# A change to a kernel

A Trainium2 kernel in Tile for eight cores. Each change is traced through the code before it is run; then its result is given, and at the end why.

## The inputs

From the reference program:

~~~python
D_MODEL = 1024
BATCH = 1
SEQ = 1024
DEPTH = 1
GRID_W = 64
D_MIX = D_MODEL
D_CONV = D_MIX // 2
D_ATTN = D_MIX - D_CONV
HEAD_DIM = 64
N_HEADS = D_ATTN // HEAD_DIM
CONV_WIDTH = 31
NA_ROWS = 8
NA_COLS = 16
D_FF = -(-8 * D_MODEL // (3 * 256)) * 256
D_IN = 2 * D_CONV + 3 * D_ATTN
EPS = 1e-6
kernel_name = "hybrid_conformer_conv_neighbourhood_attn_block"
_drawn_inputs = setup_float32
def setup_float32(seed: int = 0) -> dict:
    key = jax.random.key(0)
    ks = jax.random.split(key, 16)
    f32 = jnp.float32
    n = lambda k, shape, s: (jax.random.normal(k, shape, f32) * s).astype(f32)
    return {
        "x": n(ks[0], (BATCH, SEQ, D_MODEL), 1.0),
        "norm1_g": 1.0 + n(ks[1], (DEPTH, D_MODEL), 0.02),
        "w_in": n(ks[2], (DEPTH, D_MODEL, D_IN), D_MODEL ** -0.5),
        "q_norm_g": 1.0 + n(ks[3], (DEPTH, HEAD_DIM), 0.02),
        "k_norm_g": 1.0 + n(ks[4], (DEPTH, HEAD_DIM), 0.02),
        "rpb": n(ks[5], (DEPTH, N_HEADS, 2 * NA_ROWS - 1, 2 * NA_COLS - 1), 0.1),
        "dw_kernel": n(ks[6], (DEPTH, CONV_WIDTH, D_CONV), CONV_WIDTH ** -0.5),
        "dw_bias": n(ks[7], (DEPTH, D_CONV), 0.02),
        "conv_ln_g": 1.0 + n(ks[8], (DEPTH, D_CONV), 0.02),
        "conv_ln_b": n(ks[9], (DEPTH, D_CONV), 0.02),
        "w_out": n(ks[10], (DEPTH, D_MIX, D_MODEL), D_MIX ** -0.5),
        "norm2_g": 1.0 + n(ks[11], (DEPTH, D_MODEL), 0.02),
        "w_gate": n(ks[12], (DEPTH, D_MODEL, D_FF), D_MODEL ** -0.5),
        "w_up": n(ks[13], (DEPTH, D_MODEL, D_FF), D_MODEL ** -0.5),
        "w_down": n(ks[14], (DEPTH, D_FF, D_MODEL), D_FF ** -0.5),
    }
def setup_float32(seed=0):
    import zlib
    import numpy as np
    out = dict(_drawn_inputs(seed))
    spreads = {}
    factors = {'norm1_g': 5.151,
     'q_norm_g': 8.0,
     'k_norm_g': 8.0,
     'rpb': 5.783,
     'dw_bias': 11.391,
     'conv_ln_g': 19.796,
     'conv_ln_b': 19.197,
     'norm2_g': 4.093}
    for name, (base, spread) in spreads.items():
        noise = np.random.default_rng([zlib.crc32(name.encode()), seed]).standard_normal(out[name].shape)
        drawn = base * np.exp(spread * noise) if base else spread * noise
        out[name] = __import__('jax').numpy.asarray(drawn.astype(out[name].dtype))
    for name, factor in factors.items():
        out[name] = (out[name] * factor).astype(out[name].dtype)
    return out
def setup_inputs():
    return {k: jnp.asarray(v).astype(jnp.bfloat16) for k, v in setup_float32(0).items()}
~~~

## The kernel

This version passes the check below.

~~~python
import re
import ml_dtypes
import numpy as np
import concourse.bass as bass
from concourse import mybir
from concourse.libnrt import (
    PhysicalAddress,
    get_dma_mask_from_physical,
    logical_to_physical_core_id,
)
G = [list(range(8))]
BF = mybir.dt.bfloat16
F32 = mybir.dt.float32
ACT = mybir.ActivationFunctionType
ALU = mybir.AluOpType
AX = mybir.AxisListType
POOL = mybir.EngineType.Pool
SP = mybir.EngineType.SP
AE = mybir.EngineType.Activation
EPS = 1e-6
NEG = -1e30
def input_shard_spec():
    every = ("core_a", "core_b", "hbm")
    return {
        "rpb": (None, every, None, None),
        "dw_kernel": (None, None, every),
        "dw_bias": (None, every),
        "w_gate": (None, None, "hbm"),
        "w_up": (None, None, "hbm"),
        "w_down": (None, None, "hbm"),
    }
def phys(arm, r):
    lg = arm.logical
    return logical_to_physical_core_id(lg - lg % 8 + r, arm.node_id_4 & 1, trn_type="TRN2")
def route(arm, r):
    dst = phys(arm, r)
    pa = PhysicalAddress.from_phys(dst, node_id=arm.node_id_4)
    return dict(
        pid=pa.pnc,
        routing_id=arm.pa.rid,
        dma_engine_mask=get_dma_mask_from_physical(arm.pa.phys, dst),
    )
def n_inc(arm, src, dst):
    return bin(get_dma_mask_from_physical(phys(arm, src), phys(arm, dst))).count("1")
def bc(ap, dims):
    return bass.AP(tensor=ap.tensor, offset=ap.offset, ap=[list(ap.ap[0])] + [list(d) for d in dims])
ORDER = (
    "zag1a:P zqk1a:P zag0a:P zag1b:P zqk1b:P tg1:A U1:D zag0b:P qsq1:A pss1:P tg0:A zqk0a:P loadL:A U0:D "
    "zqk0b:P Ln1:A cv1_0:P qsq0:A cv1_1:P Ex1:A pss0:P Ln0:A k1:D cv1_2:P cv1_3:P Ex0:A q1:D cv0_0:P k0:D "
    "s7:P s6:P co1:A cv0_1:P sb7:D s4:P cv0_2:P p7:A sb6:D cv0_3:P q0:D p6:A s2:P rd7:D n7:P sb4:D xi0:P "
    "co0:A s5:P s1:P rd6:D T7:P sb2:D bc:P xi3:P p4:A s0:P sb5:D s3:P n6:P sb0:D zv0_0:P zv0_1:P p2:A "
    "sb3:D zv0_2:P zv0_3:P p5:A rd4:D rd2:D n2:P pb7:D on0:A T6:P pm:P sb1:D p0:A zv1_0:P zv1_1:P zv1_2:P "
    "n4:P rd5:D xc:D T4:P p1:A xq:D n5:P zv1_3:P pvv:P rd0:D p3:A pb4:D T2:P n0:P rd1:D T5:P on1:A lnv:D "
    "n1:D lnr:P rd3:D T0:P pb2:D v7:P loadS:A pb5:D T1:P pln:P n3:P pb0:D pb1:D v5:P yc0:D v0:P T3:P "
    "pb6:A yc1:D v1:P pb3:A v2:P yt0:D v6:P si0:A v4:P v3:P yt1:D sa1:A xi1:P sa0:D xi2:P xc01_1:P si1:A "
    "xc01_0:P xc01_3:P xc23_0:P ba:P xc23_3:P xc23_2:P xc01_2:P xc23_1:P xa0:P x2_0:A xa2:P x2_2:A xa1:P "
    "tr0:P h2_0:D xa3:P x2_1:A tr2:P h2_2:D tr1:P gu0:P h2_1:D x2_3:D gu2:P tr3:P h2_3:D gu1:P gu3:P "
).split()
BANKS = (
    "zag0:2 zqk0:3 qss0:0 pc0:0 zv0:0 po0:3 zag1:0 zqk1:1 qss1:0 pc1:2 zv1:2 po1:2 s0:7 pT0:3 s1:5 pT1:5 "
    "s2:3 pT2:0 s3:3 pT3:1 s4:2 pT4:5 s5:1 pT5:1 s6:4 pT6:7 s7:1 pT7:2 pm:3 pvv:3 pln:0 px0:4 ph0:4 px1:1 "
    "ph1:1 px2:0 ph2:0 px3:6 ph3:6 gu0:4 gu1:3 gu2:2 pw:4 pp:5 pb:4 xT0:6 xT1:7 pR2:1 gu3:0 gu4:4 gu5:3 "
    "gu6:2 gu7:0 gu8:4 gu9:3 gu10:2 pd0:5 pd1:6 pd2:5 pd3:6 pd4:5 "
).split()
def constants():
    ident = np.eye(128, dtype=np.float32)
    p = np.arange(128)
    jbig = (p[:, None] + np.arange(248)[None, :] == 183).astype(np.float32)
    blk = (p[:, None] // 64 == p[None, :] // 64).astype(np.float32)
    i2 = (p[:, None] % 64 == np.arange(64)[None, :]).astype(np.float32)
    qr, qc = p // 8, p % 8
    st = np.clip(qr - 4, 0, 8)
    kr = np.arange(16)
    row = np.where((kr[None] >= st[:, None]) & (kr[None] < st[:, None] + 8), 0.0, NEG)
    u = np.arange(24)
    col = np.where((u[None] >= qc[:, None]) & (u[None] <= qc[:, None] + 15), 0.0, NEG)
    rest = np.concatenate([jbig, blk, i2, row, col], axis=1).astype(np.float32)
    return ident.astype(ml_dtypes.bfloat16), rest.astype(ml_dtypes.bfloat16)
def kernel(tc, ins, outs):
    nc = tc.nc
    x, w_in, out = ins["x"][0], ins["w_in"][0], outs[0][0]
    c_ident, c_rest = constants()
    d_ident = nc.inline_tensor(c_ident, name="c_ident")
    d_rest = nc.inline_tensor(c_rest, name="c_rest")
    bank_of = dict(kv.split(":") for kv in BANKS)
    with tc.sbuf_pool(name="sb", bufs=1) as sb, tc.psum_pool(name="ps", bufs=1) as ps, \
            tc.sbuf_pool(name="wk", bufs=2) as wk:
        def T(shape, dt, name):
            return sb.tile(shape, dt, name=name)
        def PS(shape, dt, name):
            return ps.tile(shape, dt, name=name, tag="b" + bank_of[name])
        ident = T([128, 128], BF, "ident")
        rest = T([128, 248 + 128 + 64 + 16 + 24], BF, "rest")
        jbig, blk1 = rest[:, 0:248], rest[:, 248:376]
        i2, rowm, colm = rest[:, 376:440], rest[:, 440:456], rest[:, 456:480]
        xown = T([128, 1024], BF, "xown")
        xt = T([128, 1024], BF, "xt")
        win = T([128, 8, 5, 64], BF, "win")
        prg = T([8, 128], BF, "prg")
        prm = T([53, 128], BF, "prm")
        f2 = T([128, 24], BF, "f2")
        wo = T([128, 8, 1024], BF, "wo")
        wg = T([128, 8, 1408], BF, "wg")
        wu = T([128, 8, 1408], BF, "wu")
        wd = T([128, 22, 512], BF, "wd")
        ho = T([128, 2, 512], BF, "ho")
        hT = [T([128, 8, 512], BF, f"hT{i}") for i in range(2)]
        mixc = T([128, 4, 128], BF, "mixc")
        mixa = T([128, 4, 128], BF, "mixa")
        x2res = T([128, 2, 512], BF, "x2res")
        h2o = T([128, 8, 128], BF, "h2o")
        h2p = T([128, 8, 128], BF, "h2p")
        rp2 = T([128, 128], F32, "rp2")
        act = T([128, 11, 256], BF, "act")
        actp = T([128, 11, 256], BF, "actp")
        fin = T([128, 8, 1024], BF, "fin")
        ACTP = [(0, 4), (4, 8), (8, 11)]
        with tc.collective(
            replica_groups=G,
            shared_outs=[hT[0][:], hT[1][:], mixc[:], mixa[:], x2res[:], h2p[:], rp2[:], actp[:], fin[:]],
            sems=13,
        ) as cc:
            s_c, s_a, s_h, s_x, s_r = cc.sems[0:5]
            s_act = cc.sems[5:8]
            s_f = cc.sems[8:11]
            s_z = cc.sems[11:13]
            wiv = w_in.rearrange("(k p) (g n) -> p k g n", p=128, g=5)
            def ld(o, i):
                return nc.sync.dma_start(out=o, in_=i)
            def ldw(g):
                ld(win[:, :, g, :], wiv[:, :, g, bass.ds(pid * 64, 64)])
            xv = x.rearrange("(r cb c) d -> cb r c d", r=16, cb=8)
            for arm in tc.SwitchCoreId([SP], n=128):
                ld(xt[:], xv[arm.logical % 8])
            nc.scalar.dma_start(out=ident[:], in_=d_ident[:, :])
            nc.scalar.dma_start(out=prg[:], in_=ins["norm1_g"][0].rearrange("(k p) -> k p", p=128))
            nc.scalar.preload_act_table_set("natural_log_exp_and_others")
            pid = nc.sync.partition_id()
            for g in range(4):
                ldw(g)
            par = nc.sync.snap(pid % 2)
            opar = nc.sync.snap(1 - par)
            nc.vector.memset(prm[:], 0.0)
            nc.vector.memset(f2[:], 0.0)
            def ldq(o, i):
                return nc.gpsimd.dma_start(out=o, in_=i)
            rp = ins["rpb"][0, 0]
            ldq(prm[2 + 2:2 + 33, 0:64], ins["dw_kernel"][0])
            ldq(prm[2 + 1:2 + 32, 64:128], ins["dw_kernel"][0])
            ldq(rest[:], d_rest[:, :])
            ldq(f2[0:120, :], bass.AP(tensor=rp.tensor, offset=rp.offset, ap=[[31, 15], [1, 8], [1, 24]]))
            for h in range(2):
                ldq(prm[0:1, 64 * h:64 * h + 64], ins["q_norm_g" if h == 0 else "k_norm_g"][:, :])
            for h in range(2):
                ld(prm[1:2, 64 * h:64 * h + 64], ins["dw_bias"][:, :])
            ld(prm[36:44, :], ins["norm2_g"][0].rearrange("(k p) -> k p", p=128))
            for i, nm in enumerate(("conv_ln_g", "conv_ln_b")):
                ld(prm[44 + 4 * i:48 + 4 * i, :], ins[nm][0].rearrange("(r a p) -> a r p", r=8, a=4))
            wov = ins["w_out"][0].rearrange("(h r a p) n -> h a r p n", h=2, r=8, a=4)
            def ld_wo():
                nc.gpsimd.memset(win[0:1, 0, 4, 0:2], 0.0)
                nc.gpsimd.memset(wo[0:1, :, 0:2], 0.0)
                ldw(4)
                for h in range(2):
                    for a in range(4):
                        ld(wo[:, 4 * h + a, :], wov[h, a])
                ld(xown[:], x.rearrange("(p c) d -> c p d", c=8)[bass.ds(pid, 1)].squeeze(0))
            gv = ins["w_gate"][0].rearrange("(k p) n -> p k n", p=128)
            uv = ins["w_up"][0].rearrange("(k p) n -> p k n", p=128)
            FFC = [(0, 256), (256, 640), (640, 1024), (1024, 1408)]
            def ld_ff(c):
                lo, hi = FFC[c]
                ld(wg[:, :, lo:hi], gv[:, :, lo:hi])
                ld(wu[:, :, lo:hi], uv[:, :, lo:hi])
            def ld_ff_after(c):
                lo = FFC[c][0]
                nc.gpsimd.memset(wg[0:1, 0, lo:lo + 2], 0.0)
                nc.gpsimd.memset(wu[0:1, 0, lo:lo + 2], 0.0)
                ld_ff(c)
            epsb = T([128, 1], F32, "epsb")
            nc.vector.memset(epsb[:], EPS)
            identf = T([128, 128], F32, "identf")
            mhalf = T([128, 1], F32, "mhalf")
            nc.vector.memset(mhalf[:], -0.5)
            avg = T([128, 128], BF, "avg")
            nc.vector.memset(avg[:], 1.0 / 512)
            ones_v = T([128, 8, 128], BF, "ones_v")
            nc.vector.memset(ones_v[:, :, 64:128], 1.0)
            qT = T([128, 1024], BF, "qT")
            kT = T([128, 1024], BF, "kT")
            nc.vector.memset(qT[64:128, :], 0.0)
            nc.vector.memset(kT[64:128, :], 0.0)
            U = T([128, 528], BF, "U")
            nc.vector.memset(U[:, 0:8], 0.0)
            nc.vector.memset(U[:, 520:528], 0.0)
            gcol = T([128, 8], F32, "gcol")
            pcol = T([128, 53], F32, "pcol")
            ssq = T([128, 2], F32, "ssq")
            rx = T([128, 1], F32, "rx")
            gq = T([128, 1], F32, "gq")
            gk = T([128, 1], F32, "gk")
            M = T([128, 17, 2, 64], BF, "M")
            kp = T([128, 34], BF, "kp")
            bedge = T([128, 3, 128], BF, "bedge")
            bint = T([128, 3, 128], BF, "bint")
            def z_mm(pz, g, h, kh):
                for kk in range(4):
                    hv = hT[kh][:, :, 128 * kk:128 * kk + 128]
                    if g == 0:
                        rhs = hv.rearrange("p b (r c) -> p r b c", r=16)[:, 8 * h:8 * h + 8]
                        dst = pz[:].rearrange("p (r b c) -> p r b c", r=8, b=8)
                    else:
                        rhs = hv[:, 4 * h:4 * h + 4]
                        dst = pz[:].rearrange("p (a b) -> p a b", a=4)
                    nc.tensor.matmul(
                        dst, lhsT=win[:, 4 * kh + kk, g:g + 2, :].rearrange("p a b -> p (a b)"), rhs=rhs,
                        start=(kh == 0 and kk == 0), stop=(kh == 1 and kk == 3))
            tile = {}
            def psum(name, shape, dt=F32):
                if name not in tile:
                    tile[name] = PS(shape, dt, name)
                return tile[name]
            srca = T([64, 8, 128], BF, "srca")
            srcc = T([64, 8, 128], BF, "srcc")
            xc = T([128, 4, 128], BF, "xc")
            xq = T([128, 4, 128], BF, "xq")
            yc = T([128, 4, 128], F32, "yc")
            cs = T([128, 4, 128], BF, "cs")
            lnv = T([128, 1], F32, "lnv")
            lnr = T([128, 1], F32, "lnr")
            x2 = T([128, 1024], BF, "x2")
            def W(shape, dt, name, tag, bufs):
                if name not in tile:
                    tile[name] = wk.tile(shape, dt, name=name, tag=tag, bufs=bufs)
                return tile[name]
            def copy(eng, dst, src):
                if eng == "A":
                    nc.scalar.activation(dst, src, ACT.Copy)
                else:
                    nc.vector.tensor_copy(out=dst, in_=src)
            def op_zag(i, e, part):
                z_mm(psum(f"zag{i}", [128, 512]), 0, i, part)
            def op_zqk(i, e, part):
                z_mm(psum(f"zqk{i}", [128, 512]), 2, i, part)
            def op_tg(i, e):
                nc.scalar.activation(W([64, 512], F32, f"tg{i}", "tg", 2)[:], tile[f"zag{i}"][64:128, :], ACT.Tanh, scale=0.5)
            def op_U(i, e):
                tv = tile[f"tg{i}"][:].rearrange("p (m t) -> p t m", t=2)
                av = tile[f"zag{i}"][0:64, :].rearrange("p (m t) -> p t m", t=2)
                for t in range(2):
                    nc.vector.scalar_tensor_tensor(U[64 * t:64 * t + 64, 8 + 256 * i:264 + 256 * i], tv[:, t], 1.0,
                                                   av[:, t], ALU.add, ALU.mult)
            def op_loadL(i, e):
                nc.scalar.preload_act_table_set("natural_log_exp_and_others")
            def op_loadS(i, e):
                nc.scalar.preload_act_table_set("silu_and_others")
            def op_qsq(i, e):
                nc.scalar.activation(W([128, 512], BF, f"qsq{i}", "qsq", 2)[:], tile[f"zqk{i}"][:], ACT.Square)
            def op_pss(i, e):
                nc.tensor.matmul(psum(f"qss{i}", [128, 512])[:], lhsT=blk1, rhs=tile[f"qsq{i}"][:], start=True, stop=True)
            def op_Ln(i, e):
                nc.scalar.activation(W([128, 512], F32, f"qR{i}", "f512", 2)[:], tile[f"qss{i}"][:], ACT.Ln,
                                     scale=1.0 / 64, bias=epsb[:])
            def op_Ex(i, e):
                nc.scalar.activation(tile[f"qR{i}"][:], tile[f"qR{i}"][:], ACT.Exp, scale=-0.5)
            def qk_ap(i, dst, g, lo):
                nc.vector.scalar_tensor_tensor(dst[0:64, 512 * i:512 * i + 512], tile[f"zqk{i}"][lo:lo + 64, :],
                                               g[lo:lo + 64, :], tile[f"qR{i}"][lo:lo + 64, :], ALU.mult, ALU.mult)
            def op_q(i, e):
                qk_ap(i, qT, gq, 0)
            def op_k(i, e):
                qk_ap(i, kT, gk, 64)
            def op_zv(i, e, j):
                pv = psum(f"zv{i}", [128, 4, 64])
                for k in range(8):
                    nc.tensor.matmul(pv[:, j, :], lhsT=hT[k // 4][:, 4 * i + j, 128 * (k % 4):128 * (k % 4) + 128],
                                     rhs=win[:, k, 4, :], start=(k == 0), stop=(k == 7))
            def op_on(i, e):
                copy(e, ones_v[:, 4 * i:4 * i + 4, 0:64], tile[f"zv{i}"][:])
            TAPS = (0, 5, 9, 13, 17)
            def op_cv(i, e, c):
                pc = psum(f"pc{i}", [128, 256])
                for d in range(TAPS[c], TAPS[c + 1]):
                    nc.tensor.matmul(pc[:], lhsT=M[:, d].rearrange("p a b -> p (a b)"),
                                     rhs=U[:, d + 256 * i:d + 256 * i + 256], start=(d == 0), stop=(d == 16))
            def op_co(i, e):
                for t in range(2):
                    nc.scalar.activation(
                        srcc[:].rearrange("p (c t) m -> p t m c", t=2)[:, t, 64 * i:64 * i + 64],
                        tile[f"pc{i}"][64 * t:64 * t + 64, :].rearrange("p (m c) -> p m c", c=4),
                        ACT.Identity, bias=pcol[64 * t:64 * t + 64, 1:2])
            def send(dst, src, sem):
                inc = cc.remote_dma_broadcast_einops(
                    dst[:], src[:], remote_sem=sem, rearrange="R (a p) S t -> S (R p) a t", sizes=dict(a=4, p=16))
                cc.wait_inc(sem, inc, acquire=[dst[:]])
            def op_bc(i, e):
                send(mixc, srcc, s_c)
                ld_ff_after(1)
            def op_ba(i, e):
                send(mixa, srca, s_a)
                ld_ff_after(2)
            def keys(j):
                lo, hi = max(j - 1, 0), min(j + 2, 8)
                return lo, hi - lo
            def op_s(j, e):
                lo, n = keys(j)
                nc.tensor.matmul(psum(f"s{j}", [128, 384])[:, 0:128 * n], lhsT=qT[:, 128 * j:128 * j + 128],
                                 rhs=kT[:, 128 * lo:128 * (lo + n)], start=True, stop=True)
            SBUFS = 3 * [("sbias", 3)] + 2 * [("tg", 2)] + 2 * [("f512", 2)] + [("sbias", 3)]
            sb_done = []
            def op_sb(j, e):
                lo, n = keys(j)
                bt = bint[:] if 0 < j < 7 else (bedge[:, 1:3] if j == 0 else bedge[:, 0:2])
                nc.vector.tensor_tensor_reduce(
                    W([128, 384], F32, f"sb{j}", *SBUFS[len(sb_done)])[:, 0:128 * n], tile[f"s{j}"][:, 0:128 * n],
                    bt.rearrange("p a b -> p (a b)"), scale=-1.0, scalar=3e38, op0=ALU.add, op1=ALU.min,
                    accum_out=W([128, 1], F32, f"nm{j}", "nm", 8)[:])
                sb_done.append(j)
            def op_p(j, e):
                n = 128 * keys(j)[1]
                nc.scalar.activation(W([128, 384], BF, f"p{j}", "p", 8)[:, 0:n], tile[f"sb{j}"][:, 0:n], ACT.Exp,
                                     bias=tile[f"nm{j}"][:], scale=-1.0, accum_out=W([128, 1], F32, f"den{j}", "den", 8)[:])
            def op_rd(j, e):
                nc.vector.reciprocal(W([128, 1], F32, f"rd{j}", "rd", 8)[:], tile[f"den{j}"][:])
            def op_n(j, e):
                pv = tile[f"p{j}"][:, 0:128 * keys(j)[1]]
                (nc.gpsimd if e == "P" else nc.vector).tensor_scalar(pv, pv, tile[f"rd{j}"][:], 1.0, ALU.mult, ALU.mult)
            def op_T(j, e):
                pt = psum(f"pT{j}", [128, 3, 128], BF)
                for b in range(keys(j)[1]):
                    nc.tensor.transpose(pt[:, b, :], tile[f"p{j}"][:, 128 * b:128 * b + 128], ident[:])
            def op_pb(j, e):
                n = keys(j)[1]
                copy(e, W([128, 3, 128], BF, f"ptb{j}", "ptb", 6)[:, 0:n], tile[f"pT{j}"][:, 0:n])
            def op_v(j, e):
                lo, n = keys(j)
                po = psum(f"po{j // 4}", [128, 4, 128])
                for b in range(n):
                    nc.tensor.matmul(po[:, j % 4, :], lhsT=ones_v[:, lo + b, :], rhs=tile[f"ptb{j}"][:, b, :],
                                     start=(b == 0), stop=(b == n - 1))
            def op_sa(i, e):
                copy(e, srca[:].rearrange("p c (r b) -> p b r c", b=8)[:, 4 * i:4 * i + 4],
                     tile[f"po{i}"][0:64].rearrange("p b (r c) -> p b r c", c=8))
            def op_pm(i, e):
                pm = psum("pm", [128, 128])
                for a in range(4):
                    nc.tensor.matmul(pm[:], lhsT=avg[:], rhs=mixc[:, a, :], start=(a == 0), stop=(a == 3))
            def op_xc(i, e):
                nc.vector.tensor_tensor(xc[:], mixc[:], bc(tile["pm"][:], [(0, 4), (1, 128)]), ALU.subtract)
            def op_xq(i, e):
                nc.vector.tensor_tensor(xq[:], xc[:], xc[:], ALU.mult)
            def op_pvv(i, e):
                pvv = psum("pvv", [128, 1])
                for a in range(4):
                    nc.tensor.matmul(pvv[:], lhsT=xq[:, a, :], rhs=avg[:, 0:1], start=(a == 0), stop=(a == 3))
            def op_lnv(i, e):
                nc.vector.tensor_scalar(lnv[:], tile["pvv"][:], EPS, None, ALU.add)
            def op_lnr(i, e):
                nc.gpsimd.tensor_tensor(lnr[:], lnv[:], mhalf[:], ALU.pow)
            def op_pln(i, e):
                nc.tensor.matmul(psum("pln", [128, 128])[:], lhsT=bc(lnr[:], [(0, 128)]), rhs=identf[:], start=True, stop=True)
            def op_yc(i, e):
                hs = slice(2 * i, 2 * i + 2)
                nc.vector.tensor_tensor(yc[:, hs], xc[:, hs], bc(tile["pln"][:], [(0, 2), (1, 128)]), ALU.mult)
            def op_yt(i, e):
                for a in range(2 * i, 2 * i + 2):
                    nc.vector.tensor_scalar(yc[:, a], yc[:, a], pcol[:, 44 + a:45 + a], pcol[:, 48 + a:49 + a],
                                            ALU.mult, ALU.add)
            def op_si(i, e):
                hs = slice(2 * i, 2 * i + 2)
                nc.scalar.activation(cs[:, hs], yc[:, hs], ACT.Silu)
            def op_xi(q, e):
                nc.tensor.matmul(psum(f"px{q}", [128, 256])[:], lhsT=ident[:], rhs=xown[:, 256 * q:256 * q + 256],
                                 start=True, stop=False)
            done_w = {q: 0 for q in range(4)}
            def wout(q, cols):
                for c in cols:
                    done_w[q] += 1
                    nc.tensor.matmul(tile[f"px{q}"][:], lhsT=cs[:, c, :] if c < 4 else mixa[:, c - 4, :],
                                     rhs=wo[:, c, 256 * q:256 * q + 256], start=False, stop=(done_w[q] == 8))
            def op_xc01_(q, e):
                wout(q, (0, 1))
            def op_xc23_(q, e):
                wout(q, (2, 3))
            def op_xa(q, e):
                wout(q, (4, 5, 6, 7))
            def op_x2_(q, e):
                copy(e, x2[:, 256 * q:256 * q + 256], tile[f"px{q}"][:])
            def op_tr(q, e):
                ph = psum(f"ph{q}", [128, 2, 128], BF)
                for k in range(2):
                    nc.tensor.transpose(ph[:, k, :], x2[:, 256 * q + 128 * k:256 * q + 128 * k + 128], ident[:])
            def op_h2_(q, e):
                nc.vector.tensor_tensor(h2o[:, 2 * q:2 * q + 2], tile[f"ph{q}"][:],
                                        bc(pcol[:, 36 + 2 * q:38 + 2 * q], [(1, 2), (0, 128)]), ALU.mult)
            gu_done = []
            def up(b, s, hh, ks=range(8), first=True, last=True):
                pgu = psum(f"gu{b}", [128, 2, 2, 128])
                whole = first and last
                for w, wt in enumerate((wg, wu)):
                    for k in ks:
                        nc.tensor.matmul(pgu[:, w, s, :], lhsT=wt[:, k, 128 * b:128 * b + 128], rhs=hh[:, k, :],
                                         start=(first and k == ks[0] and (whole or w == 0)),
                                         stop=(last and k == ks[-1] and (whole or w == 1)))
            def op_gu(q, e):
                for b in range(3):
                    up(b, 0, h2o, range(2 * q, 2 * q + 2), first=not gu_done, last=len(gu_done) == 3)
                gu_done.append(q)
            def win_scale(eng, g0, g1):
                for k in range(8):
                    eng.tensor_scalar(win[:, k, g0:g1], win[:, k, g0:g1], gcol[:, k:k + 1], 1.0, ALU.mult, ALU.mult)
            ENG = mybir.EngineType
            OPS = {k: v for k, v in locals().items() if k.startswith("op_")}
            with tc.manual_schedule(engines={ENG.PE, ENG.Activation, ENG.DVE, ENG.Pool, ENG.SP}):
                pw = PS([128, 128], F32, "pw")
                def warm(n):
                    for _ in range(n):
                        nc.tensor.matmul(pw[:], lhsT=avg[:], rhs=avg[:], start=True, stop=True)
                warm(22)
                pp = PS([128, 64], BF, "pp")
                xs = T([128, 1024], BF, "xs")
                nc.scalar.activation(xs[:, 0:512], xt[:, 0:512], ACT.Square, accum_out=ssq[:, 0:1])
                nc.vector.scalar_tensor_tensor(xs[:, 512:1024], xt[:, 512:1024], 1.0, xt[:, 512:1024],
                                               ALU.mult, ALU.mult, accum_out=ssq[:, 1:2])
                nc.vector.tensor_scalar(ssq[:, 1:2], ssq[:, 1:2], 1.0 / 1024, EPS, ALU.mult, ALU.add)
                nc.scalar.activation(rx[:], ssq[:, 0:1], ACT.Ln, bias=ssq[:, 1:2], scale=1.0 / 1024)
                nc.scalar.activation(rx[:], rx[:], ACT.Exp, scale=-0.5)
                nc.scalar.preload_act_table_set("exp_and_others")
                nc.tensor.transpose(pp[:, 56:64], prg[:, :], ident[0:8, 0:8])
                nc.vector.tensor_copy(out=gcol[:], in_=pp[:, 56:64])
                warm(14)
                for i in range(2):
                    nc.vector.tensor_scalar(xs[:, 512 * i:512 * i + 512], xt[:, 512 * i:512 * i + 512], rx[:], 1.0,
                                            ALU.mult, ALU.mult)
                for i in range(2):
                    pt = PS([128, 4, 128], BF, f"xT{i}")
                    for k in range(4):
                        nc.tensor.transpose(pt[:, k, :], xs[:, 512 * i + 128 * k:512 * i + 128 * k + 128], ident[:])
                    nc.vector.tensor_copy(out=ho[:, i, :], in_=pt[:].rearrange("p a b -> p (a b)"))
                    inc = cc.remote_dma_broadcast_einops(hT[i][:], ho[:, i, :], remote_sem=s_z[i], repeat="R p f -> S p R f")
                    cc.wait_inc(s_z[i], inc, acquire=[hT[i][:]])
                ld_wo()
                ld_ff(0)
                win_scale(nc.vector, 0, 2)
                win_scale(nc.vector, 2, 4)
                warm(40)
                nc.tensor.transpose(pp[:, 0:53], prm[:, :], ident[0:53, 0:53])
                nc.vector.tensor_copy(out=pcol[:], in_=pp[:, 0:53])
                nc.vector.tensor_scalar(gq[:], pcol[:, 0:1], 0.125, None, ALU.mult)
                nc.vector.tensor_copy(out=gk[:], in_=pcol[:, 0:1])
                nc.gpsimd.tensor_scalar(kp[:], pcol[:, 2:36], 0.5, 1.0, ALU.mult, ALU.mult)
                for t in range(2):
                    kv = kp[:].rearrange("p (d t) -> p d t", t=2)[:, :, 1 - t]
                    nc.gpsimd.tensor_tensor(
                        M[:, :, t, :], bc(i2, [(0, 17), (1, 64)]),
                        bc(kv, [(2, 17), (0, 64)]), ALU.mult)
                win_scale(nc.gpsimd, 4, 5)
                nc.gpsimd.tensor_copy(out=identf[:], in_=ident[:])
                warm(8)
                pb = PS([128, 16, 24], F32, "pb")
                for kr in range(16):
                    nc.tensor.matmul(pb[:, kr, :], lhsT=jbig[:, 120 - 8 * kr:248 - 8 * kr], rhs=f2[:], start=True, stop=True)
                for b in range(3):
                    nc.vector.tensor_tensor(
                        bedge[:, b, :].rearrange("p (r c) -> p r c", r=16),
                        pb[:, :, 8 * b:8 * b + 8], bc(rowm, [(1, 16), (0, 8)]), ALU.add)
                for b in range(3):
                    nc.vector.tensor_tensor(
                        bint[:, b, :].rearrange("p (r c) -> p r c", r=16),
                        bedge[:, b, :].rearrange("p (r c) -> p r c", r=16),
                        bc(colm[:, 8 * b:8 * b + 8], [(0, 16), (1, 8)]), ALU.add)
                for entry in ORDER:
                    m = re.fullmatch(r"([A-Za-z]+(?:2_|01_|23_)?)(\d*)(a|b|_\d)?:(.)", entry)
                    name, idx, part, eng = m.groups()
                    args = () if part is None else ({"a": 0, "b": 1}.get(part, None) if part in "ab" else int(part[1:]),)
                    OPS["op_" + name](int(idx) if idx else None, eng, *args)
                dv = ins["w_down"][0].rearrange("(h k p) n -> h p k n", h=2, p=128)
                ssq2 = T([128, 2], F32, "ssq2")
                def sq2(i):
                    sq = wk.tile([128, 512], BF, name=f"x2sq{i}", tag="qsq")
                    nc.scalar.activation(sq[:], x2[:, 512 * i:512 * i + 512], ACT.Square, accum_out=ssq2[:, i:i + 1])
                sq2(0)
                sq2(1)
                ss = T([128, 1], F32, "ss")
                nc.vector.tensor_tensor(ss[:], ssq2[:, 0:1], ssq2[:, 1:2], ALU.add)
                r2l = T([128, 1], F32, "r2l")
                nc.vector.tensor_scalar(r2l[:], ss[:], 1.0 / 1024, EPS, ALU.mult, ALU.add)
                r2 = T([128, 1], BF, "r2")
                nc.gpsimd.tensor_tensor(r2[:], r2l[:], mhalf[:], ALU.pow)
                RR = T([128, 256], F32, "RR")
                for arm in tc.SwitchCoreId([POOL], n=128):
                    me = arm.logical % 8
                    p_, o_ = me & 1, me ^ 1
                    cc.remote_dma(h2p[:], h2o[:], remote_sem=s_h, **route(arm, o_))
                    cc.remote_dma(x2res[:, 0, :], x2[:, 512 * p_:512 * p_ + 512], remote_sem=s_x, **route(arm, me))
                    cc.remote_dma(x2res[:, 1, :], x2[:, 512 - 512 * p_:1024 - 512 * p_], remote_sem=s_x, **route(arm, o_))
                cc.wait_inc(s_h, 16, acquire=[h2p[:]])
                cc.wait_inc(s_x, 32, acquire=[x2res[:]])
                pR2 = PS([128, 128], F32, "pR2")
                nc.tensor.matmul(pR2[:], lhsT=bc(r2[:], [(0, 128)]), rhs=ident[:], start=True, stop=True)
                nc.scalar.activation(RR[:, 0:128], pR2[:], ACT.Copy)
                for arm in tc.SwitchCoreId([POOL], n=128):
                    me = arm.logical % 8
                    cc.remote_dma(rp2[:], RR[:, 0:128], remote_sem=s_r, **route(arm, me ^ 1))
                cc.wait_inc(s_r, 16, acquire=[rp2[:]])
                ld_ff_after(3)
                nc.gpsimd.memset(wd[0:1, 0, 0:2], 0.0)
                nc.gpsimd.memset(wd[0:1, 11, 0:2], 0.0)
                ld(wd[:, 0:11, :], dv[bass.ds(par, 1)].squeeze(0))
                ld(wd[:, 11:22, :], dv[bass.ds(opar, 1)].squeeze(0))
                up(3, 0, h2o)
                nc.vector.tensor_copy(out=RR[:, 128:256], in_=rp2[:])
                def act_block(b):
                    gr = wk.tile([128, 256], F32, name=f"gr{b}", tag="gr")
                    nc.vector.tensor_tensor(gr[:], tile[f"gu{b}"][:, 0].rearrange("p a b -> p (a b)"), RR[:], ALU.mult)
                    nc.scalar.activation(gr[:], gr[:], ACT.Silu)
                    ur = wk.tile([128, 256], F32, name=f"ur{b}", tag="ur")
                    nc.vector.tensor_tensor(ur[:], tile[f"gu{b}"][:, 1].rearrange("p a b -> p (a b)"), RR[:], ALU.mult)
                    nc.vector.tensor_tensor(act[:, b, :], ur[:], gr[:], ALU.mult)
                for ci, (b0, b1) in enumerate(ACTP):
                    for b in range(b0, b1):
                        if f"gu{b}" not in tile:
                            up(b, 0, h2o)
                        up(b, 1, h2p)
                        act_block(b)
                    for arm in tc.SwitchCoreId([POOL], n=128):
                        me = arm.logical % 8
                        cc.remote_dma(actp[:, b0:b1, :], act[:, b0:b1, :], remote_sem=s_act[ci], **route(arm, me ^ 1))
                    cc.wait_inc(s_act[ci], 16, acquire=[actp[:, b0:b1, :]])
                res = T([128, 2, 512], BF, "res")
                ov = out.rearrange("(p j) d -> p j d", j=8)
                for f, (s, c0, c1) in enumerate(((0, 0, 512), (1, 0, 256), (1, 256, 512))):
                    pd = PS([128, c1 - c0], F32, f"pd{f}")
                    for b in range(22):
                        src = act[:, b, 128 * s:128 * s + 128] if b < 11 else actp[:, b - 11, 128 - 128 * s:256 - 128 * s]
                        nc.tensor.matmul(pd[:], lhsT=src, rhs=wd[:, b, c0:c1], start=(b == 0), stop=(b == 21))
                    nc.vector.tensor_tensor(res[:, s, c0:c1], pd[:], x2res[:, s, c0:c1], ALU.add)
                    for arm in tc.SwitchCoreId([POOL, SP], n=128):
                        me = arm.logical % 8
                        o = 512 * (me & 1)
                        if me != 0:
                            cc.remote_dma(fin[:, me ^ s, o + c0:o + c1], res[:, s, c0:c1],
                                          remote_sem=s_f[f], **route(arm, 0))
                        else:
                            nc.sync.dma_start(out=ov[:, s, c0:c1], in_=res[:, s, c0:c1])
                            view = [fin[:, r ^ s, 512 * (r & 1) + c0:512 * (r & 1) + c1] for r in range(1, 8)]
                            cc.wait_inc(s_f[f], sum(n_inc(arm, r, 0) for r in range(1, 8)), acquire=view)
                            for js, cl in ((slice(2 + s, 8, 2), 0), (slice(1 - s, 8, 2), 512)):
                                nc.sync.dma_start(out=ov[:, js, cl + c0:cl + c1], in_=fin[:, js, cl + c0:cl + c1])
~~~

## The check

Each version is built for the chip and then run in the instruction-level simulator with its race detector on. The run must end, and the outputs must be finite and agree with the reference within bounds. A version can fail by a data race, a semaphore race, a deadlock, NaN or inf, wrong values, a read of memory that it has not written, or a refusal by the build. The simulator fills memory that was never written with NaN and refuses most reads of bytes that still belong to an earlier tile. Tile gives a tile its slot at its first write; tiles of one tag take their slots in the order in which the code first writes them, while other ready work may be reordered; a deadlock over slots is found when the kernel is built.

## Change 1, to the kernel above

~~~diff
--- before.py
+++ after.py
@@ -45,22 +45,23 @@
 def bc(ap, dims):
     return bass.AP(tensor=ap.tensor, offset=ap.offset, ap=[list(ap.ap[0])] + [list(d) for d in dims])
 ORDER = (
-    "zag1a:P zqk1a:P zag0a:P zag1b:P zqk1b:P tg1:A U1:D zag0b:P qsq1:A pss1:P tg0:A zqk0a:P loadL:A U0:D "
-    "zqk0b:P Ln1:A cv1_0:P qsq0:A cv1_1:P Ex1:A pss0:P Ln0:A k1:D cv1_2:P cv1_3:P Ex0:A q1:D cv0_0:P k0:D "
-    "s7:P s6:P co1:A cv0_1:P sb7:D s4:P cv0_2:P p7:A sb6:D cv0_3:P q0:D p6:A s2:P rd7:D n7:P sb4:D xi0:P "
-    "co0:A s5:P s1:P rd6:D T7:P sb2:D bc:P xi3:P p4:A s0:P sb5:D s3:P n6:P sb0:D zv0_0:P zv0_1:P p2:A "
-    "sb3:D zv0_2:P zv0_3:P p5:A rd4:D rd2:D n2:P pb7:D on0:A T6:P pm:P sb1:D p0:A zv1_0:P zv1_1:P zv1_2:P "
-    "n4:P rd5:D xc:D T4:P p1:A xq:D n5:P zv1_3:P pvv:P rd0:D p3:A pb4:D T2:P n0:P rd1:D T5:P on1:A lnv:D "
-    "n1:D lnr:P rd3:D T0:P pb2:D v7:P loadS:A pb5:D T1:P pln:P n3:P pb0:D pb1:D v5:P yc0:D v0:P T3:P "
-    "pb6:A yc1:D v1:P pb3:A v2:P yt0:D v6:P si0:A v4:P v3:P yt1:D sa1:A xi1:P sa0:D xi2:P xc01_1:P si1:A "
-    "xc01_0:P xc01_3:P xc23_0:P ba:P xc23_3:P xc23_2:P xc01_2:P xc23_1:P xa0:P x2_0:A xa2:P x2_2:A xa1:P "
-    "tr0:P h2_0:D xa3:P x2_1:A tr2:P h2_2:D tr1:P gu0:P h2_1:D x2_3:D gu2:P tr3:P h2_3:D gu1:P gu3:P "
+    "zqk1_0:P zag1_0:P zag0_0:P zqk1_1:P zag0_1:P zag1_1:P zag0_2:P zqk1_2:P zag1_2:P zqk1_3:P zag0_3:P "
+    "qsq1:A tg0:A zag1_3:P pss1:P tg1:A U0:D zqk0_0:P loadL:A zqk0_1:P U1:D zqk0_2:P zqk0_3:P Ln1:A "
+    "cv0_0:P Ex1:A cv1_0:P qsq0:A q1:D cv1_1:P k1:D pss0:P cv1_2:P Ln0:A s7:P sb7:D s6:P Ex0:A s5:P "
+    "cv1_3:P sb6:D p7:A cv0_1:P co1:A sb5:D cv0_2:P cv0_3:P rd7:D n7:P k0:D p6:A co0:A T7:P s4:P q0:D "
+    "s1:P rd6:D n6:P sb4:D s0:P s3:P pb7:A sb1:D p4:A xi2:P bc:P s2:P sb0:D xi1:P T6:P p1:A sb3:D zv0_0:P "
+    "zv0_1:P rd4:D zv0_2:P zv0_3:P n4:P p0:A pb6:D sb2:D pm:P rd0:D p3:A n0:P zv1_0:P T4:P rd1:D xc:D "
+    "p5:A n1:P zv1_1:P zv1_2:P rd3:D zv1_3:P xq:D p2:A rd5:D n3:P T0:P n5:D pvv:P T1:P lnv:D pb0:D on1:A "
+    "T5:P pb1:D on0:A lnr:P T3:P v0:P loadS:A rd2:D pb4:D v1:P n2:P pln:P pb5:D pb3:D v6:P v5:P yc1:D "
+    "T2:P pb2:A v7:P yc0:D v4:P yt1:D xi0:P si1:A sa1:D xi3:P v3:P v2:P sa0:A xc23_0:P yt0:D xc23_1:P "
+    "si0:A xc23_3:P xc23_2:P xc01_3:P ba:P xc01_2:P xc01_0:P xc01_1:P xa1:P xa3:P x2_1:A xa2:P x2_3:A "
+    "tr1:P x2_2:A h2_1:D xa0:P tr3:P tr2:P gu1:P x2_0:A h2_2:D gu2:P h2_3:D tr0:P gu3:P h2_0:D gu0:P "
 ).split()
 BANKS = (
-    "zag0:2 zqk0:3 qss0:0 pc0:0 zv0:0 po0:3 zag1:0 zqk1:1 qss1:0 pc1:2 zv1:2 po1:2 s0:7 pT0:3 s1:5 pT1:5 "
-    "s2:3 pT2:0 s3:3 pT3:1 s4:2 pT4:5 s5:1 pT5:1 s6:4 pT6:7 s7:1 pT7:2 pm:3 pvv:3 pln:0 px0:4 ph0:4 px1:1 "
-    "ph1:1 px2:0 ph2:0 px3:6 ph3:6 gu0:4 gu1:3 gu2:2 pw:4 pp:5 pb:4 xT0:6 xT1:7 pR2:1 gu3:0 gu4:4 gu5:3 "
-    "gu6:2 gu7:0 gu8:4 gu9:3 gu10:2 pd0:5 pd1:6 pd2:5 pd3:6 pd4:5 "
+    "zag0:2 zqk0:4 qss0:2 pc0:1 zv0:4 po0:4 zag1:1 zqk1:0 qss1:3 pc1:3 zv1:0 po1:6 s0:5 pT0:2 s1:4 pT1:7 "
+    "s2:6 pT2:0 s3:0 pT3:0 s4:6 pT4:6 s5:6 pT5:5 s6:5 pT6:2 s7:0 pT7:3 pm:2 pvv:5 pln:7 px0:5 ph0:2 px1:3 "
+    "ph1:3 px2:1 ph2:1 px3:2 ph3:2 gu0:3 gu1:4 gu2:6 pw:3 pp:5 pb:6 xT0:6 xT1:7 pR2:1 gu3:0 gu4:3 gu5:4 "
+    "gu6:6 gu7:0 gu8:3 gu9:4 gu10:6 pd0:2 pd1:5 pd2:2 pd3:5 pd4:2 "
 ).split()
 def constants():
     ident = np.eye(128, dtype=np.float32)
@@ -103,8 +104,8 @@
         wg = T([128, 8, 1408], BF, "wg")
         wu = T([128, 8, 1408], BF, "wu")
         wd = T([128, 22, 512], BF, "wd")
-        ho = T([128, 2, 512], BF, "ho")
-        hT = [T([128, 8, 512], BF, f"hT{i}") for i in range(2)]
+        ho = T([128, 4, 256], BF, "ho")
+        hT = [T([128, 8, 256], BF, f"hT{i}") for i in range(4)]
         mixc = T([128, 4, 128], BF, "mixc")
         mixa = T([128, 4, 128], BF, "mixa")
         x2res = T([128, 2, 512], BF, "x2res")
@@ -117,13 +118,13 @@
         ACTP = [(0, 4), (4, 8), (8, 11)]
         with tc.collective(
             replica_groups=G,
-            shared_outs=[hT[0][:], hT[1][:], mixc[:], mixa[:], x2res[:], h2p[:], rp2[:], actp[:], fin[:]],
-            sems=13,
+            shared_outs=[hT[0][:], hT[1][:], hT[2][:], hT[3][:], mixc[:], mixa[:], x2res[:], h2p[:], rp2[:], actp[:], fin[:]],
+            sems=15,
         ) as cc:
             s_c, s_a, s_h, s_x, s_r = cc.sems[0:5]
             s_act = cc.sems[5:8]
             s_f = cc.sems[8:11]
-            s_z = cc.sems[11:13]
+            s_z = cc.sems[11:15]
             wiv = w_in.rearrange("(k p) (g n) -> p k g n", p=128, g=5)
             def ld(o, i):
                 return nc.sync.dma_start(out=o, in_=i)
@@ -203,9 +204,9 @@
             kp = T([128, 34], BF, "kp")
             bedge = T([128, 3, 128], BF, "bedge")
             bint = T([128, 3, 128], BF, "bint")
-            def z_mm(pz, g, h, kh):
-                for kk in range(4):
-                    hv = hT[kh][:, :, 128 * kk:128 * kk + 128]
+            def z_mm(pz, g, h, kq):
+                for kk in range(2):
+                    hv = hT[kq][:, :, 128 * kk:128 * kk + 128]
                     if g == 0:
                         rhs = hv.rearrange("p b (r c) -> p r b c", r=16)[:, 8 * h:8 * h + 8]
                         dst = pz[:].rearrange("p (r b c) -> p r b c", r=8, b=8)
@@ -213,8 +214,8 @@
                         rhs = hv[:, 4 * h:4 * h + 4]
                         dst = pz[:].rearrange("p (a b) -> p a b", a=4)
                     nc.tensor.matmul(
-                        dst, lhsT=win[:, 4 * kh + kk, g:g + 2, :].rearrange("p a b -> p (a b)"), rhs=rhs,
-                        start=(kh == 0 and kk == 0), stop=(kh == 1 and kk == 3))
+                        dst, lhsT=win[:, 2 * kq + kk, g:g + 2, :].rearrange("p a b -> p (a b)"), rhs=rhs,
+                        start=(kq == 0 and kk == 0), stop=(kq == 3 and kk == 1))
             tile = {}
             def psum(name, shape, dt=F32):
                 if name not in tile:
@@ -273,7 +274,7 @@
             def op_zv(i, e, j):
                 pv = psum(f"zv{i}", [128, 4, 64])
                 for k in range(8):
-                    nc.tensor.matmul(pv[:, j, :], lhsT=hT[k // 4][:, 4 * i + j, 128 * (k % 4):128 * (k % 4) + 128],
+                    nc.tensor.matmul(pv[:, j, :], lhsT=hT[k // 2][:, 4 * i + j, 128 * (k % 2):128 * (k % 2) + 128],
                                      rhs=win[:, k, 4, :], start=(k == 0), stop=(k == 7))
             def op_on(i, e):
                 copy(e, ones_v[:, 4 * i:4 * i + 4, 0:64], tile[f"zv{i}"][:])
@@ -406,8 +407,8 @@
                 for b in range(3):
                     up(b, 0, h2o, range(2 * q, 2 * q + 2), first=not gu_done, last=len(gu_done) == 3)
                 gu_done.append(q)
-            def win_scale(eng, g0, g1):
-                for k in range(8):
+            def win_scale(eng, g0, g1, k0=0, k1=8):
+                for k in range(k0, k1):
                     eng.tensor_scalar(win[:, k, g0:g1], win[:, k, g0:g1], gcol[:, k:k + 1], 1.0, ALU.mult, ALU.mult)
             ENG = mybir.EngineType
             OPS = {k: v for k, v in locals().items() if k.startswith("op_")}
@@ -429,25 +430,29 @@
                 nc.tensor.transpose(pp[:, 56:64], prg[:, :], ident[0:8, 0:8])
                 nc.vector.tensor_copy(out=gcol[:], in_=pp[:, 56:64])
                 warm(14)
-                for i in range(2):
-                    nc.vector.tensor_scalar(xs[:, 512 * i:512 * i + 512], xt[:, 512 * i:512 * i + 512], rx[:], 1.0,
-                                            ALU.mult, ALU.mult)
-                for i in range(2):
-                    pt = PS([128, 4, 128], BF, f"xT{i}")
-                    for k in range(4):
-                        nc.tensor.transpose(pt[:, k, :], xs[:, 512 * i + 128 * k:512 * i + 128 * k + 128], ident[:])
-                    nc.vector.tensor_copy(out=ho[:, i, :], in_=pt[:].rearrange("p a b -> p (a b)"))
+                for lo, hi in ((0, 256), (256, 512), (512, 1024)):
+                    nc.vector.tensor_scalar(xs[:, lo:hi], xt[:, lo:hi], rx[:], 1.0, ALU.mult, ALU.mult)
+                xT = [PS([128, 4, 128], BF, f"xT{i}") for i in range(2)]
+                for k in range(8):
+                    nc.tensor.transpose(xT[k // 4][:, k % 4, :], xs[:, 128 * k:128 * k + 128], ident[:])
+                for i in range(4):
+                    nc.vector.tensor_copy(out=ho[:, i, :], in_=xT[i // 2][:, 2 * (i % 2):2 * (i % 2) + 2].rearrange("p a b -> p (a b)"))
                     inc = cc.remote_dma_broadcast_einops(hT[i][:], ho[:, i, :], remote_sem=s_z[i], repeat="R p f -> S p R f")
                     cc.wait_inc(s_z[i], inc, acquire=[hT[i][:]])
                 ld_wo()
                 ld_ff(0)
-                win_scale(nc.vector, 0, 2)
-                win_scale(nc.vector, 2, 4)
-                warm(40)
+                warm(8)
+                pb = PS([128, 16, 24], F32, "pb")
+                for kr in range(16):
+                    nc.tensor.matmul(pb[:, kr, :], lhsT=jbig[:, 120 - 8 * kr:248 - 8 * kr], rhs=f2[:], start=True, stop=True)
+                warm(9)
                 nc.tensor.transpose(pp[:, 0:53], prm[:, :], ident[0:53, 0:53])
+                win_scale(nc.vector, 0, 4, 0, 4)
                 nc.vector.tensor_copy(out=pcol[:], in_=pp[:, 0:53])
+                win_scale(nc.vector, 0, 4, 4, 8)
                 nc.vector.tensor_scalar(gq[:], pcol[:, 0:1], 0.125, None, ALU.mult)
                 nc.vector.tensor_copy(out=gk[:], in_=pcol[:, 0:1])
+                warm(8)
                 nc.gpsimd.tensor_scalar(kp[:], pcol[:, 2:36], 0.5, 1.0, ALU.mult, ALU.mult)
                 for t in range(2):
                     kv = kp[:].rearrange("p (d t) -> p d t", t=2)[:, :, 1 - t]
@@ -456,10 +461,6 @@
                         bc(kv, [(2, 17), (0, 64)]), ALU.mult)
                 win_scale(nc.gpsimd, 4, 5)
                 nc.gpsimd.tensor_copy(out=identf[:], in_=ident[:])
-                warm(8)
-                pb = PS([128, 16, 24], F32, "pb")
-                for kr in range(16):
-                    nc.tensor.matmul(pb[:, kr, :], lhsT=jbig[:, 120 - 8 * kr:248 - 8 * kr], rhs=f2[:], start=True, stop=True)
                 for b in range(3):
                     nc.vector.tensor_tensor(
                         bedge[:, b, :].rearrange("p (r c) -> p r c", r=16),
@@ -470,9 +471,9 @@
                         bedge[:, b, :].rearrange("p (r c) -> p r c", r=16),
                         bc(colm[:, 8 * b:8 * b + 8], [(0, 16), (1, 8)]), ALU.add)
                 for entry in ORDER:
-                    m = re.fullmatch(r"([A-Za-z]+(?:2_|01_|23_)?)(\d*)(a|b|_\d)?:(.)", entry)
+                    m = re.fullmatch(r"([A-Za-z]+(?:2_|01_|23_)?)(\d*)(_\d)?:(.)", entry)
                     name, idx, part, eng = m.groups()
-                    args = () if part is None else ({"a": 0, "b": 1}.get(part, None) if part in "ab" else int(part[1:]),)
+                    args = () if part is None else (int(part[1:]),)
                     OPS["op_" + name](int(idx) if idx else None, eng, *args)
                 dv = ins["w_down"][0].rearrange("(h k p) n -> h p k n", h=2, p=128)
                 ssq2 = T([128, 2], F32, "ssq2")
~~~

### Trace

1. Hunks in order.
- `ORDER`: z products go from two parts (`a`, `b`) to four (`_0`..`_3`); most entries are reordered; x2_3 and pb7 move to ACT, pb6, pb3 and sa/pb engines shift.
- `BANKS`: nearly every PSUM tile gets a new bank tag (b0..b7, one slot each).
- `ho` becomes [128,4,256], `hT` four tiles of [128,8,256].
- `shared_outs` lists four hT; `sems=15`; `s_z = cc.sems[11:15]`.
- `z_mm` loops over two k-blocks with `kq` 0..3; `op_zv` uses `k // 2`, `k % 2`.
- `win_scale` takes a k range.
- Prologue: xs scaled in three pieces, eight transposes first, then four copy/broadcast/wait rounds; `pb` matmuls move up; `win_scale` is split around the `pcol` copy.
- The ORDER regex drops `a|b`.

2. Space and indices. hT was 2 x 8 x 512 and is 4 x 8 x 256 elements; ho stays 1024 per partition, so SBUF does not grow. k=0 reads hT[0] columns 0:128, k=3 reads hT[1] 128:256, k=7 reads hT[3] 128:256. `2 * kq + kk` pairs these with win block 0, 3, 7. ho copy i takes `xT[i // 2][:, 2 * (i % 2):...]`: i=0 blocks 0,1; i=2 blocks 4,5; i=3 blocks 6,7. The k mapping agrees.

3. Semaphores: sems 0:5, 5:8, 8:11, 11:15 sum to 15. Each hT[i] has its own semaphore, its own broadcast, and `cc.wait_inc(s_z[i], inc, acquire=[hT[i][:]])` before any reader. Can increments of one broadcast meet another's wait? No, none is shared, and each hT is written once by the peers.

4. Prologue PSUM. xT0 is b6, xT1 b7, pp b5, pw b3. `pb` is also b6, and its matmuls now come after the four ho copies in code, so its slot waits on ho copies 0 and 1, which depend only on the transposes. Could copy 0 on VectorE read bank 6 while TensorE writes it? All transposes precede the copy in code, so the dependency covers the whole bank; the Trainium skill calls same-bank access by two engines a collision, and this order prevents it. `warm` writes only pw in b3, and qss1 (b3) is first written after the last warm. `pcol` still precedes gq, gk and kp. `win_scale(0,4,0,4)` plus `(0,4,4,8)` covers k 0..7 and g 0..3 once; g=4 stays on GpSimd.

5. Regex. `zqk1_0` gives zqk,1,_0; `xc01_3` gives xc01_,3 with no part; `x2_1` gives x2_,1; `gu1` gives gu,1. All names resolve.

6. Accumulation in z. For zag1 the order is _0, _1, _2, then _3 after tg0; zag0, zqk1 and zqk0 are also ascending. start falls on kq=0, kk=0 and stop on kq=3, kk=1. The four tiles sit in b2, b1, b0, b4, so one tile's start clears no other's bits. zag1_3 precedes tg1.

7. Bank successions, question: does any first write wait on a reader listed later?
- b0: zqk1 (qsq1,q1,k1) → s7 (sb7) → s3 (sb3) → zv1 (on1) → pT3 (pb3) → pT2 (pb2) → gu3.
- b1: zag1 (tg1,U1) → pc0 (co0) → px2 (x2_2) → ph2 (h2_2) → pR2.
- b2: zag0 → qss0 (Ln0) → pT6 (pb6) → pm (xc) → pT0 (pb0) → px3 (x2_3) → ph3 (h2_3) → ph0 (h2_0) → pd0.
- b3: qss1 (Ln1) → pc1 (co1) → pT7 (pb7) → px1 (x2_1) → ph1 (h2_1) → gu0.
- b4: zqk0 (q0,k0) → s1 (sb1) → zv0 (on0) → po0 (sa0) → gu1.
- b5: pp → s6 → s0 (sb0) → pvv (lnv) → pT5 (pb5) → px0 (x2_0) → pd1.
- b6: pb → s5 (sb5) → s4 (sb4) → s2 (sb2) → pT4 (pb4) → po1 (sa1) → gu2.
- b7: xT1 → pT1 (pb1) → pln (yc1, yc0).
In every row the reader in brackets stands before the next tile's first write in ORDER: q0 before s1, on0 before v0, pb4 before v6, h2_3 before tr0. The later gu3..gu10 reuse b0,b3,b4,b6 only after the preceding `act_block`.

8. Tag `ptb`, six slots. First writes: pb7, pb6, pb0, pb1, pb4, pb5, then pb3 seventh, pb2 eighth. Does pb3 need ptb7's slot? v7 is listed after T2, and T2's bank 0 waits on pb3; that would close a cycle if slots strictly rotated. But v0 and v1 precede pb3, so ptb0 and ptb1 are already released, and slots come from a free pool at first write. pb3 therefore takes a slot freed by v0 or v1, both ahead of T2 on TensorE. pb2 has the other, or those of v6 and v5. No cycle follows.

9. Score slots. sb order is 7,6,5 (sbias), 4,1 (tg), 0,3 (f512), 2 (sbias). sb4 and sb1 follow U0 and U1; sb0 follows q1 and k1; sb3 follows k0 and q0; sb2 follows p7 and p6. 128x384 fp32 is 1536 bytes against 2048 in the tg slot.

10. Data order in attention. s7, s6, s5 read kT from 640 or 512 up, all from k1. s4 reads kT 384:768 and stands after k0; s3..s0 stand after q0. For each j the chain sb, p, rd, n, T, pb, v is ascending: rd2 follows p2, n2 follows rd2, T2 follows n2, v2 follows pb2. n on GpSimd touches SBUF only; n5 is on VectorE.

11. Conv. cv0 with d=16 reads U 16:272, which needs U1's columns 264:272; U1 precedes cv0_0 in the list. cv1 reads from 256, needing U0, also earlier. co1 and co0 precede bc. mixc's wait precedes pm, and no core needs mixc to reach its own bc, so the exchange has no cycle.

12. Tables. tg0 and tg1 run Tanh under `exp_and_others`; loadL precedes Ln1; the last Exp, p2, precedes loadS; si1 and si0 follow it. After loadS only Copy, Silu and Square appear, and the Trainium skill places cheap functions in every set.

13. Output projection. xi0..xi3 precede their wout calls; each q gets 2+2+4 columns with stop on the eighth. si1 precedes xc23 and si0 precedes xc01; ba precedes the xa entries. x2_1 follows xa1, tr1 follows x2_1, h2_q precedes gu_q. `gu_done` sets start on the first call (q=1) and stop on the fourth (q=0), whatever their indices.

14. No fault has been found. The riskiest new access is pb3's slot in `ptb` together with pT2 following pT3 in bank 0; v0 and v1 standing before pb3 close it through the free pool. The forecast is a pass, with a slot deadlock as the remaining risk.

Verdict before the run: it passes the check (chance of passing: 85 in 100).

### Result

The version passed the check.

## Why change 1 passed

A near version deadlocked:

~~~text
concourse.bass_interp.DeadlockException: Deadlock detected!
Tile pb_414 (needed by I-415, InstMatmult from kernel.py::447) is waiting for a slot of tag 'b3' of pool 'ps' (bufs=1); all of that tag's slots are held by pw_320.
If the tiles on a line above must be live at the same time, raise bufs= for their tag or give some of them another tag.
Core 0, ins I-416, InstMatmult from kernel.py::447 deadlocked waiting for instruction I-415, InstMatmult from kernel.py::447 to start in instruction I-416
Core 0, ins I-417, InstMatmult from kernel.py::447 deadlocked waiting for instruction I-415, InstMatmult from kernel.py::447 to start in instruction I-417
[cut]
~~~

From that version to this one:

~~~diff
--- before.py
+++ after.py
@@ -46,21 +46,21 @@
     return bass.AP(tensor=ap.tensor, offset=ap.offset, ap=[list(ap.ap[0])] + [list(d) for d in dims])
 ORDER = (
-    "zag1_0:P zqk1_0:P zag0_0:P zag0_1:P zag1_1:P zqk1_1:P zag1_2:P zag0_2:P zqk1_2:P zqk1_3:P zag0_3:P "
-    "qsq1:A zag1_3:P tg0:A tg1:A pss1:P U0:D zqk0_0:P loadL:A U1:D zqk0_1:P zqk0_2:P zqk0_3:P Ln1:A "
-    "cv0_0:P qsq0:A cv0_1:P Ex1:A pss0:P q1:D cv0_2:P cv0_3:P Ln0:A k1:D Ex0:A k0:D cv1_0:P co0:A s6:P "
-    "s5:P sb6:D cv1_1:P s4:P p6:A sb5:D cv1_2:P q0:D cv1_3:P p5:A s0:P rd6:D s2:P n6:P co1:A sb4:D s3:P "
-    "rd5:D sb0:D s1:P sb3:D p4:A bc:P xi1:P xi0:P sb1:D xi3:P zv0_0:P zv0_1:P zv0_2:P p0:A n5:P rd4:D "
-    "p1:A T5:P sb2:D n4:P pb5:D T6:P pb6:D p2:A zv0_3:P pm:P T4:P rd1:D n1:P rd0:D xc:D p3:A s7:P zv1_0:P "
-    "zv1_1:P rd2:D pb4:A xq:D zv1_2:P n2:P rd3:D zv1_3:P on0:A pvv:P sb7:D T1:P on1:A lnv:D lnr:P T2:P "
-    "p7:A v4:P n3:D T3:P pb1:D pb2:D loadS:A rd7:D v6:P pb3:D pln:P n7:D v5:P n0:P yc1:D T0:P T7:P yc0:D "
-    "pb7:A v2:P yt1:D v1:P pb0:A v3:P si1:A xi2:P v7:P yt0:D sa1:D v0:P sa0:A xc23_2:P xc23_1:P si0:A "
-    "ba:P xc23_0:P xc01_2:P xc01_1:P xc23_3:P xc01_0:P xc01_3:P xa3:P xa0:P x2_3:D xa1:P x2_0:D tr3:P "
-    "xa2:P x2_1:A h2_3:D tr0:P tr1:P h2_0:D gu3:P h2_1:D gu0:P x2_2:D tr2:P gu1:P h2_2:D gu2:P "
+    "zqk1_0:P zag1_0:P zag0_0:P zqk1_1:P zag0_1:P zag1_1:P zag0_2:P zqk1_2:P zag1_2:P zqk1_3:P zag0_3:P "
+    "qsq1:A tg0:A zag1_3:P pss1:P tg1:A U0:D zqk0_0:P loadL:A zqk0_1:P U1:D zqk0_2:P zqk0_3:P Ln1:A "
+    "cv0_0:P Ex1:A cv1_0:P qsq0:A q1:D cv1_1:P k1:D pss0:P cv1_2:P Ln0:A s7:P sb7:D s6:P Ex0:A s5:P "
+    "cv1_3:P sb6:D p7:A cv0_1:P co1:A sb5:D cv0_2:P cv0_3:P rd7:D n7:P k0:D p6:A co0:A T7:P s4:P q0:D "
+    "s1:P rd6:D n6:P sb4:D s0:P s3:P pb7:A sb1:D p4:A xi2:P bc:P s2:P sb0:D xi1:P T6:P p1:A sb3:D zv0_0:P "
+    "zv0_1:P rd4:D zv0_2:P zv0_3:P n4:P p0:A pb6:D sb2:D pm:P rd0:D p3:A n0:P zv1_0:P T4:P rd1:D xc:D "
+    "p5:A n1:P zv1_1:P zv1_2:P rd3:D zv1_3:P xq:D p2:A rd5:D n3:P T0:P n5:D pvv:P T1:P lnv:D pb0:D on1:A "
+    "T5:P pb1:D on0:A lnr:P T3:P v0:P loadS:A rd2:D pb4:D v1:P n2:P pln:P pb5:D pb3:D v6:P v5:P yc1:D "
+    "T2:P pb2:A v7:P yc0:D v4:P yt1:D xi0:P si1:A sa1:D xi3:P v3:P v2:P sa0:A xc23_0:P yt0:D xc23_1:P "
+    "si0:A xc23_3:P xc23_2:P xc01_3:P ba:P xc01_2:P xc01_0:P xc01_1:P xa1:P xa3:P x2_1:A xa2:P x2_3:A "
+    "tr1:P x2_2:A h2_1:D xa0:P tr3:P tr2:P gu1:P x2_0:A h2_2:D gu2:P h2_3:D tr0:P gu3:P h2_0:D gu0:P "
 ).split()
 BANKS = (
-    "zag0:2 zqk0:4 qss0:3 pc0:0 zv0:3 po0:5 zag1:0 zqk1:1 qss1:3 pc1:3 zv1:7 po1:7 s0:4 pT0:2 s1:5 pT1:1 "
-    "s2:2 pT2:3 s3:1 pT3:2 s4:0 pT4:1 s5:2 pT5:1 s6:1 pT6:5 s7:5 pT7:3 pm:2 pvv:2 pln:1 px0:6 ph0:6 px1:0 "
-    "ph1:0 px2:1 ph2:1 px3:4 ph3:4 gu0:4 gu1:5 gu2:7 pw:3 pp:5 pb:3 xT0:6 xT1:7 pR2:1 gu3:0 gu4:4 gu5:5 "
-    "gu6:7 gu7:0 gu8:4 gu9:5 gu10:7 pd0:2 pd1:3 pd2:2 pd3:3 pd4:2 "
+    "zag0:2 zqk0:4 qss0:2 pc0:1 zv0:4 po0:4 zag1:1 zqk1:0 qss1:3 pc1:3 zv1:0 po1:6 s0:5 pT0:2 s1:4 pT1:7 "
+    "s2:6 pT2:0 s3:0 pT3:0 s4:6 pT4:6 s5:6 pT5:5 s6:5 pT6:2 s7:0 pT7:3 pm:2 pvv:5 pln:7 px0:5 ph0:2 px1:3 "
+    "ph1:3 px2:1 ph2:1 px3:2 ph3:2 gu0:3 gu1:4 gu2:6 pw:3 pp:5 pb:6 xT0:6 xT1:7 pR2:1 gu3:0 gu4:3 gu5:4 "
+    "gu6:6 gu7:0 gu8:3 gu9:4 gu10:6 pd0:2 pd1:5 pd2:2 pd3:5 pd4:2 "
 ).split()
 def constants():
~~~

The easiest place to break was the hoisted bias product. `pb = PS([128, 16, 24], F32, "pb")` and its 16 matmuls now stand before `warm(9)` and the last `warm(8)`, and both of those still write `pw`. In the earlier passing kernel `pw:4` and `pb:4` shared a bank safely, because `pb` came after the last `warm(8)`.

Here `pw:3` and `pb:6` differ. Bank 6 was held by xT0, whose last readers, ho copies 0 and 1, precede `pb`. The `bedge` adds free it before s5. Bank 3 next goes to qss1, after the last warm.

The near version had `pw:3` and `pb:3`. Its message has pb_414 (for I-415) waiting for tag 'b3', "held by pw_320", and I-416 and I-417 waiting for I-415 to start. A tile gives up its slot only after all its accessors. The remaining accessors of `pw` are the later warms. The code writes them after the `pb` matmuls on TensorE, and the message shows I-416 and I-417, the matmuls written after I-415, waiting for it to start. The later warms stand behind I-415 in the same way, so the wait closes on itself. Slots with `bufs=1` and the holder come from the message; the order of `warm` calls comes from the code. The near diff changes `ORDER` and `BANKS`, but the message concerns only the bank of `pb`.

On a chip. No chip run of this version is shown, and a pass in the simulator leaves that open.

The trace in hindsight. The forecast was right. Step 4 decided it: it put `pb` in b6 behind xT0, `pw` in b3, and qss1 after the last warm. It did not say that `warm(9)` and `warm(8)` after `pb` make a shared bank fatal; step 14 named pb3's slot as the riskiest access instead.

Step 7 is false in "The later gu3..gu10 reuse b0,b3,b4,b6 only after the preceding `act_block`": `up(3, 0, h2o)` writes gu3 before any `act_block`, and its predecessor in b0 is pT2, read by pb2. Step 10 is imprecise in its offsets: s7 reads kT from 768, s6 from 640 and s5 from 512, and all three ranges still come from k1.

The pass settles step 8's doubt about the ptb slots for this build. No step rested on left-out lines.

To carry over. When matmuls are moved ahead of later writes to a scratch PSUM tile in a fixed engine order, check that the moved tile's one-slot bank tag is not the scratch tile's, since the scratch tile holds its slot until its last access.
